# A change to a kernel

A Trainium2 kernel in Tile. Each change is traced through the code before it is run; then its result is given, and at the end why.

## The inputs

From the reference program:

~~~python
D_MODEL = 1024
BATCH = 1
SEQ = 256
DEPTH = 2
GRID_W = 64
CTX_LEN = 256
D_MIX = D_MODEL
POOL_WINDOWS = (2, 4, 8, 16)
POOL_GROUPS = len(POOL_WINDOWS)
POOL_WIDTH = D_MIX // 4
POOL_GC = POOL_WIDTH // POOL_GROUPS
HEAD_DIM = 64
N_HEADS = (D_MIX // 2) // HEAD_DIM
N_KV_HEADS = 2
GQA_GROUP = N_HEADS // N_KV_HEADS
ATTN_WIDTH = N_HEADS * HEAD_DIM
KV_WIDTH = N_KV_HEADS * HEAD_DIM
WINDOW = 128
BLOCK = 128
ROPE_BASE = 10000.0
FOUR_WIDTH = D_MIX - POOL_WIDTH - ATTN_WIDTH
FOUR_GROUPS = 4
FOUR_GC = FOUR_WIDTH // FOUR_GROUPS
POOL_OFF = 0
Q_OFF = POOL_OFF + POOL_WIDTH
K_OFF = Q_OFF + ATTN_WIDTH
V_OFF = K_OFF + KV_WIDTH
FOUR_OFF = V_OFF + KV_WIDTH
IN_WIDTH = FOUR_OFF + FOUR_WIDTH
N_EXPERT_GROUPS = 4
EXPERTS_PER_GROUP = 4
N_EXPERTS = N_EXPERT_GROUPS * EXPERTS_PER_GROUP
TOP_K_IN_GROUP = 2
D_EXPERT = D_MODEL // 2
EPS = 1e-6
NEG_INF = -1e30
kernel_name = "hybrid_pool_swa_fourier_hmoe_dit"
_drawn_inputs = setup_inputs
def setup_inputs(seed: int = 0) -> dict:
    key = jax.random.key(seed)
    ks = jax.random.split(key, 24)
    f32 = jnp.float32
    D = D_MODEL
    nrm = lambda k, shape, s: jax.random.normal(k, shape, f32) * s
    return {
        "x": nrm(ks[0], (BATCH, SEQ, D), 1.0),
        "c": nrm(ks[1], (BATCH, D), 1.0),
        "ctx": nrm(ks[2], (BATCH, CTX_LEN, D), 1.0),
        "c_ctx": nrm(ks[3], (D,), 1.0),
        "w_mod": nrm(ks[4], (DEPTH, D, 6 * D), 0.5 * D ** -0.5),
        "b_mod": nrm(ks[5], (DEPTH, 6 * D), 0.02),
        "norm1_g": 1.0 + nrm(ks[6], (DEPTH, D), 0.05),
        "w_in": nrm(ks[7], (DEPTH, D, IN_WIDTH), D ** -0.5),
        "q_norm_g": 1.0 + nrm(ks[8], (DEPTH, HEAD_DIM), 0.05),
        "k_norm_g": 1.0 + nrm(ks[9], (DEPTH, HEAD_DIM), 0.05),
        "attn_sink": nrm(ks[10], (DEPTH, N_HEADS), 0.5),
        "pool_w": nrm(ks[11], (DEPTH, POOL_GROUPS, POOL_GC, POOL_GC), POOL_GC ** -0.5),
        "pool_scale": 1.0 + nrm(ks[12], (DEPTH, POOL_WIDTH), 0.05),
        "four_w": nrm(ks[13], (DEPTH, FOUR_GROUPS, FOUR_GC, FOUR_GC), FOUR_GC ** -0.5),
        "w_out": nrm(ks[14], (DEPTH, D_MIX, D), D_MIX ** -0.5),
        "norm2_g": 1.0 + nrm(ks[15], (DEPTH, D), 0.05),
        "w_grp": nrm(ks[16], (DEPTH, D, N_EXPERT_GROUPS), D ** -0.5),
        "b_grp": nrm(ks[17], (DEPTH, N_EXPERT_GROUPS), 0.01),
        "w_rtr": nrm(ks[18], (DEPTH, D, N_EXPERTS), D ** -0.5),
        "b_rtr": nrm(ks[19], (DEPTH, N_EXPERTS), 0.01),
        "w_gate": nrm(ks[20], (DEPTH, N_EXPERTS, D, D_EXPERT), D ** -0.5),
        "w_up": nrm(ks[21], (DEPTH, N_EXPERTS, D, D_EXPERT), D ** -0.5),
        "w_down": nrm(ks[22], (DEPTH, N_EXPERTS, D_EXPERT, D), D_EXPERT ** -0.5),
    }
def setup_inputs(seed=0):
    import zlib
    import numpy as np
    out = dict(_drawn_inputs(seed))
    spreads = {}
    factors = {'norm1_g': 3.666,
     'q_norm_g': 8.0,
     'k_norm_g': 8.0,
     'attn_sink': 8.0,
     'pool_scale': 4.346,
     'b_grp': 64.0,
     'b_rtr': 36.299,
     'norm2_g': 3.112}
    for name, (base, spread) in spreads.items():
        noise = np.random.default_rng([zlib.crc32(name.encode()), seed]).standard_normal(out[name].shape)
        drawn = base * np.exp(spread * noise) if base else spread * noise
        out[name] = __import__('jax').numpy.asarray(drawn.astype(out[name].dtype))
    for name, factor in factors.items():
        out[name] = (out[name] * factor).astype(out[name].dtype)
    return out
~~~

## The kernel

This version passes the check below. Parts that the changes do not touch are left out, as marked.

~~~python
# ... lines 1 to 3 stand in the diff
import concourse.bacc as bacc
import concourse.bass as bass
import concourse.tile as tile
from concourse import mybir
from concourse.bass_utils import run_bass_kernel_spmd
F32 = mybir.dt.float32
F32R = mybir.dt.float32r
I32 = mybir.dt.int32
AF = mybir.ActivationFunctionType
ALU = mybir.AluOpType
AX = mybir.AxisListType
PSUM = bass.MemoryType.PSUM
P = 128
L = 2
D = 1024
KD = 8
N = 256
T = 512
# ... lines 22 to 24 left out
SCALE = 0.125
BIGNEG = -8e30
CAP = {0: 96, 1: 64}
PAR_BMOD, PAR_NG, PAR_WR, PAR_BR, PAR_PSC = 0, 96, 128, 448, 488
PAR_W = 492
CO_ID, CO_U, CO_ONE, CO_TOK, CO_SLOT, CO_DESC = 0, 128, 256, 384, 896, 908
CO_W = 912
MC_COS, MC_SIN, MC_MASK, MC_POOL, MC_DFT, MC_CB = 0, 128, 256, 512, 2560, 3584
MC_W = 3840
ML_G, ML_SINK, ML_PW, ML_FW = 0, 640, 648, 904
ML_W = 1032
def build(tc, ctx, a, cap=CAP):
    nc = tc.nc
    V, S, G, PE = nc.vector, nc.scalar, nc.gpsimd, nc.tensor
    cst = ctx.enter_context(tc.tile_pool(name="cst", bufs=1))
    ring = ctx.enter_context(tc.tile_pool(name="ring", bufs=5))
    ps = ctx.enter_context(tc.tile_pool(name="ps", bufs=2, space=PSUM))
    def acc():
        return ps.tile([P, 512], F32, tag="acc", name="acc", bufs=4)
    def aux():
        return ps.tile([P, 512], F32, tag="aux", name="aux", bufs=2)
    def tmp():
        return ps.tile([P, 512], F32, tag="tmp", name="tmp", bufs=2)
    def load(src):
        t = ring.tile([P, 4096], F32, tag="w", name="w")
        n = int(np.prod(src.shape[1:]))
        d = t[:, :n]
        if len(src.shape) == 3:
            d = d.rearrange("p (a b) -> p a b", a=src.shape[1])
        elif len(src.shape) == 4:
            d = d.rearrange("p (a b c) -> p a b c", a=src.shape[1], b=src.shape[2])
        nc.sync.dma_start(d, src)
# ... lines 57 to 69 stand in the diff
    tokid = co[:, CO_TOK:CO_TOK + T]
    slotid = co[:, CO_SLOT:CO_SLOT + 12]
    desc = co[:, CO_DESC:CO_DESC + 4]
    eps = cst.tile([P, 1], F32, name="eps")
    V.memset(eps, EPS)
    sc2 = c2
    S.activation(sc2, c2, AF.Silu)
    modT = [cst.tile([P, 48, 2], F32, name=f"modT{l}") for l in range(L)]
# ... lines 78 to 84 stand in the diff
            for kk in range(2):
                k = ch * 2 + kk
# ... lines 87 to 95 stand in the diff
            modT[l][:, st * 16:(st + 1) * 16, :].rearrange("p (j i) s -> p j i s", j=4),
            t.rearrange("p (i j s) -> p j i s", i=4, j=4)[:, :, :, 0:2],
            par[:, PAR_BMOD + l * 48 + st * 16:PAR_BMOD + l * 48 + (st + 1) * 16]
            .rearrange("p (j i) -> p j i", j=4)[:, :, :, None].to_broadcast([P, 4, 4, 2]),
            op=ALU.add)
        if st in (0, 2):
            i = st // 2
            sc = modT[l][:, 8:16, :] if i == 0 else modT[l][:, 32:40, :]
# ... lines 104 to 110 stand in the diff
            eng = (V, G)[k % 2]
            if k < 2:
                S.activation(part[k][:, :n], xT[:, k, :n], AF.Square)
            else:
# ... lines 115 to 120 stand in the diff
                PE.matmul(st[:, tt:tt + 1], part[j][:, tt * P:(tt + 1) * P], ones[:, 0:1],
                          start=(j == 0 and tt == 0), stop=(j == 1), skip_group_check=True)
        sd = pool.tile([P, 4], F32, tag="sd", name="sd")
# ... lines 124 to 134 stand in the diff
            V.tensor_tensor(hT[:, k, :n], xT[:, k, :n], rb[:, :n], op=ALU.mult)
            for s in range(nt // 2):
                sl = hT[:, k, s * N:(s + 1) * N]
                if s:
                    S.activation(sl, sl, AF.Identity, bias=sh[:, k, s:s + 1], scale=s1[l][i][:, k, s:s + 1])
# ... lines 140 to 158 stand in the diff
        for half in range(2):
# ... lines 160 to 165 stand in the diff
                        PE.matmul(qa[tt], lhs, w[:, kk, 0:512], start=(k == 0), stop=(k == KD - 1))
                    PE.matmul(ka[tt // 2][:, (tt % 2) * 256:(tt % 2) * 256 + 256], lhs, w[:, kk, 512:768],
                              start=(k == 0 and tt % 2 == 0), stop=(k == KD - 1), skip_group_check=True)
        for tt in range(nt):
            S.copy(pt[:, tt, 0:512], qa[tt])
        for i in range(2):
# ... lines 172 to 177 stand in the diff
                PE.matmul(fa[tt], hT[:, k, tt * P:(tt + 1) * P], w[:, k, :], start=(k == 0), stop=(k == KD - 1))
        for tt in range(nt):
            S.copy(pf[:, tt, :], fa[tt])
        kT = pool.tile([P, 2, T], F32, name="kT")
        qT = pool.tile([P, 4, T], F32, name="qT")
        for tt in range(4):
            lo = 0 if tt < nt else 8
            nh = 10 - lo
            sq = pool.tile([P, 640], F32, tag="s640", name="sqk", bufs=3)
            src = pt[:, tt, lo * 64:640]
            S.activation(sq[:, lo * 64:640], src, AF.Square)
            ss = pool.tile([P, 10], F32, tag="ss", name="ss", bufs=2)
            V.tensor_reduce(ss[:, lo:10], sq[:, lo * 64:640].rearrange("p (h c) -> p h c", c=64),
                            axis=AX.X, op=ALU.add)
            S.activation(ss[:, lo:10], ss[:, lo:10], AF.Sqrt, bias=eps, scale=1.0 / 64)
            rq = pool.tile([P, 10], F32, tag="rq", name="rq", bufs=2)
            V.reciprocal(rq[:, lo:10], ss[:, lo:10])
            qn = pool.tile([P, 640], F32, tag="s640", name="qn", bufs=3)
            V.tensor_tensor(qn[:, lo * 64:640].rearrange("p (h c) -> p h c", c=64),
                            src.rearrange("p (h c) -> p h c", c=64),
                            rq[:, lo:10, None].to_broadcast([P, nh, 64]), op=ALU.mult)
            kd = pool.tile([P, 2, 2, 64], F32, tag="kd", name="kd", bufs=1)
            if tt < 2:
                V.tensor_tensor(qn, qn, gqk, op=ALU.mult)
                t1 = pool.tile([P, 640], F32, tag="s640", name="t1", bufs=3)
                cosb = mc[:, MC_COS + tt * 64:MC_COS + tt * 64 + 64]
                V.tensor_tensor(t1.rearrange("p (h c) -> p h c", c=64), qn.rearrange("p (h c) -> p h c", c=64),
                                cosb[:, None, :].to_broadcast([P, 10, 64]), op=ALU.mult)
                t2 = pool.tile([P, 640], F32, tag="s640", name="t2", bufs=3)
                qv = qn.rearrange("p (h r x c) -> p h r x c", h=10, r=2, x=2)
                tv = t2.rearrange("p (h r x c) -> p h r x c", h=10, r=2, x=2)
                sv = mc[:, MC_SIN + tt * 64:MC_SIN + tt * 64 + 64].rearrange("p (r x c) -> p r x c", r=2, x=2)
                for x in range(2):
                    V.tensor_tensor(tv[:, :, :, x, :], qv[:, :, :, 1 - x, :],
                                    sv[:, None, :, x, :].to_broadcast([P, 10, 2, 16]), op=ALU.mult)
# ... lines 213 to 226 stand in the diff
                transpose(t[:, h * P:(h + 1) * P], kd[:, h].rearrange("p a c -> p (a c)"))
            S.copy(kT[:, :, tt * P:(tt + 1) * P], t[:, 0:256].rearrange("p (h c) -> p h c", h=2))
            if tt < nt:
                t = tmp()
                for c in range(4):
# ... lines 232 to 325 stand in the diff
                y = aux() if half == 0 else acc()
                for i, mk in enumerate(((0, 1, 6, 7), (2, 3, 4, 5))[half]):
                    PE.matmul(y[:, :n], w[:, i, d * P:(d + 1) * P], mixT[:, mk, :n], start=(i == 0), stop=(i == 3))
                for s in range(nt // 2):
# ... lines 330 to 346 stand in the diff
        def new(name, *shape):
            return pool.tile([P] + list(shape), F32, name=name)
        def b4(x, m):
            return x[:, :, None].to_broadcast([P, nt, m])
        lg = new("lg", nt, 20)
        V.tensor_tensor(lg, lp[:, :nt * 20].rearrange("p (t c) -> p t c", t=nt),
                        par[:, PAR_BR + l * 20:PAR_BR + (l + 1) * 20][:, None, :].to_broadcast([P, nt, 20]), op=ALU.add)
        dbc = desc[:, None, :].to_broadcast([P, nt, 4])
        def first_max(x, name):
            m = new(name + "m", nt)
            V.tensor_reduce(m, x, axis=AX.X, op=ALU.max)
            e = new(name + "e", nt, 4)
            V.tensor_tensor(e, x, b4(m, 4), op=ALU.is_equal)
            V.tensor_tensor(e, e, dbc, op=ALU.mult)
            w = new(name + "w", nt)
            V.tensor_reduce(w, e, axis=AX.X, op=ALU.max)
# ... lines 363 to 365 left out
        def softmax_z(x, m, name):
            d = new(name + "d", nt, 4)
            V.tensor_tensor(d, x, b4(m, 4), op=ALU.subtract)
            S.activation(d, d, AF.Exp)
            z = new(name + "z", nt)
            V.tensor_reduce(z, d, axis=AX.X, op=ALU.add)
            r = new(name + "r", nt)
            V.reciprocal(r, z)
# ... lines 374 to 376 left out
        le = new("le", nt, 16)
        V.tensor_tensor(le.rearrange("p t (g j) -> p t g j", g=4),
                        lg[:, :, 4:20].rearrange("p t (g j) -> p t g j", g=4),
                        og[:, :, :, None].to_broadcast([P, nt, 4, 4]), op=ALU.mult)
        ls = new("ls", nt, 4)
        V.tensor_reduce(ls, le.rearrange("p t (g j) -> p t j g", g=4), axis=AX.X, op=ALU.add)
        ml_, o1, w1 = first_max(ls, "a")
        ls2 = new("ls2", nt, 4)
        V.scalar_tensor_tensor(ls2, o1, -3e38, ls, op0=ALU.mult, op1=ALU.add)
        _, o2, w2 = first_max(ls2, "b")
        M = [new(f"M{i}", nt, 16) for i in range(3)]
        for i, o in enumerate((o1, o2)):
            V.tensor_tensor(M[i].rearrange("p t (g j) -> p t g j", g=4),
# ... lines 390 to 396 stand in the diff
                          start=(t2 == 0), stop=(t2 == tt))
        R = new("R", 2, nt)
        J = new("J", 2, nt)
        for i in range(2):
            t = new(f"rm{i}", nt, 16)
            V.tensor_tensor(t, rk[:, :nt * 16].rearrange("p (t c) -> p t c", t=nt), M[i], op=ALU.mult)
            V.tensor_reduce(R[:, i, :], t, axis=AX.X, op=ALU.add)
            V.tensor_scalar(J[:, i, :], (w1, w2)[i], -1.0, 4.0, op0=ALU.mult, op1=ALU.add)
        vec = rp.tile([P, 4, nt], F32, name="vec")
        gs = vec[:, 0:2, :]
        V.scalar_tensor_tensor(gs, J, 64.0, R, op0=ALU.mult, op1=ALU.add)
        if l == 0:
            hb = new("hb", 2, nt)
            V.tensor_scalar(hb, R, 64.0, None, op0=ALU.is_ge)
            t = new("jb", 2, nt)
            V.tensor_scalar(t, J, -32.0, 192.0, op0=ALU.mult, op1=ALU.add)
            V.tensor_tensor(t, t, hb, op=ALU.mult)
            V.tensor_tensor(gs, gs, t, op=ALU.add)
        gq = new("gq", nt)
        V.tensor_scalar(gq, wg, -float(W), 4.0 * W, op0=ALU.mult, op1=ALU.add)
        V.tensor_tensor(gs, gs, gq[:, None, :].to_broadcast([P, 2, nt]), op=ALU.add)
        ov = new("ov", 2, nt)
        V.tensor_scalar(ov, R, float(cap[l]), None, op0=ALU.is_ge)
        V.scalar_tensor_tensor(gs, ov, -1e6, gs, op0=ALU.mult, op1=ALU.add)
        _, pg = softmax_z(gl, mg, "sg")
        el, rl = softmax_z(ls, ml_, "sl")
        t = new("e2t", nt, 4)
        V.tensor_tensor(t, el, o2, op=ALU.mult)
        pe2 = new("pe2", nt)
        V.tensor_reduce(pe2, t, axis=AX.X, op=ALU.add)
        V.tensor_tensor(pe2, pe2, rl, op=ALU.mult)
        den = new("den", nt)
        V.tensor_tensor(den, rl, pe2, op=ALU.add)
        rden = new("rden", nt)
        V.reciprocal(rden, den)
        V.tensor_tensor(rl, rl, pg, op=ALU.mult)
        V.tensor_tensor(pe2, pe2, pg, op=ALU.mult)
        V.tensor_tensor(vec[:, 2, :], rl, rden, op=ALU.mult)
        V.tensor_tensor(vec[:, 3, :], pe2, rden, op=ALU.mult)
        h2 = [rp.tile([P, nt, D], F32R, name=f"h2{x}") for x in "hl"]
        for tt in range(nt):
            for i in range(2):
                t = tmp()
                for c in range(4):
                    transpose(t[:, c * P:(c + 1) * P], hT[:, i * 4 + c, tt * P:(tt + 1) * P])
                hi = h2[0][:, tt, i * 512:(i + 1) * 512]
                S.copy(hi, t)
                V.tensor_tensor(h2[1][:, tt, i * 512:(i + 1) * 512], t, hi.bitcast(F32), op=ALU.subtract)
        wov = new("wov", 2, nt)
        V.tensor_tensor(wov, ov, vec[:, 2:4, :], op=ALU.mult)
        gov = hp.tile([P, nt, 16], F32, name="gov")
        V.tensor_tensor(gov, M[0], b4(wov[:, 0, :], 16), op=ALU.mult)
        V.tensor_tensor(M[1], M[1], b4(wov[:, 1, :], 16), op=ALU.mult)
        V.tensor_tensor(gov, gov, M[1], op=ALU.add)
        anyv = new("anyv", 1)
        V.tensor_reduce(anyv, ov, axis=AX.XY, op=ALU.add)
        ap_ = tmp()
        PE.matmul(ap_[:, 0:1], ones, anyv, start=True, stop=True)
        flag = hp.tile([P, 1], I32, name="flag")
        V.tensor_copy(flag, ap_[:, 0:1])
        return hT, h2, vec, gov, flag
    def overflow(l, nt, hT, gov, flag, pool):
        n = nt * P
        fv = nc.values_load(flag[0:1, 0:1], min_val=0, max_val=4096,
                            skip_runtime_bounds_check_because="a count of at most 1024 pairs")
        with tc.If(fv > 0):
            for e in range(16):
                q, j = divmod(e, 4)
                aT = pool.tile([P, 4, T], F32, tag="oa", name="oa", bufs=1)
                for m, src in enumerate((a["wg"], a["wu"])):
                    w = pool.tile([P, KD, DE], F32, tag="ow", name="ow", bufs=1)
                    for ch in range(4):
                        nc.sync.dma_start(w[:, 2 * ch:2 * ch + 2, :], src[l, q, ch][:, :, j, :])
                    for f in range(4):
                        g = acc()
                        for k in range(KD):
                            PE.matmul(g[:, :n], w[:, k, f * P:(f + 1) * P], hT[:, k, :n],
                                      start=(k == 0), stop=(k == KD - 1))
                        if m == 0:
                            S.activation(aT[:, f, :n], g[:, :n], AF.Silu)
# ... lines 477 to 482 left out
                for tt in range(nt):
                    for hf in range(2):
                        y = acc()
                        for f in range(4):
                            PE.matmul(y, aT[:, f, tt * P:(tt + 1) * P], wd[:, hf, f // 2, f % 2, :],
                                      start=(f == 0), stop=(f == 3))
                        ya = pool.tile([P, 512], F32, tag="ya", name="ya", bufs=1)
                        V.tensor_scalar(ya, y, gov[:, tt, e:e + 1], None, op0=ALU.mult)
                        t = tmp()
# ... lines 492 to 498 left out
    def experts(l, nt, h2, vec, pool, last):
# ... lines 500 to 525 left out
        def slots(q):
            SS = pool.tile([P, nst, n], F32R, tag="SS", name="SS", bufs=2)
            gt = pool.tile([P, nst], F32, tag="gt", name="gt", bufs=2)
            for st in range(nst):
                sid = slotid[:, q * nst + st:q * nst + st + 1]
                g2 = pool.tile([P, 2], F32, tag="g2", name="g2", bufs=2)
                for i in range(2):
                    t = pool.tile([P, n], F32, tag="sj", name="sj", bufs=2)
                    V.scalar_tensor_tensor(t, bc[:, i, :n], sid, bc[:, 2 + i, :n], op0=ALU.is_equal, op1=ALU.mult,
                                           accum_out=g2[:, i:i + 1])
                V.tensor_tensor(gt[:, st:st + 1], g2[:, 0:1], g2[:, 1:2], op=ALU.add)
                t = pool.tile([P, n], F32, tag="sj", name="sj", bufs=2)
                V.tensor_scalar(t, bc[:, 0, :n], sid, None, op0=ALU.is_equal)
                V.scalar_tensor_tensor(SS[:, st, :], bc[:, 1, :n], sid, t, op0=ALU.is_equal, op1=ALU.add)
            return SS, gt
        def tiles(k, last_k, lhs, w, out):
            seq = []
            for pr in range(2):
                for e in range(2):
                    j = 2 * pr + e
                    seq.append((out[pr][e * 64:(e + 1) * 64, :], lhs[:, j * 64:(j + 1) * 64], w[:, j, :]))
# ... lines 547 to 550 left out
            for o, lh, r in seq:
                PE.matmul(o, lh, r, start=(k == 0), stop=last_k, skip_group_check=True)
        XT = gather(0)
        bc = pool.tile([P, 4, T], F32, name="bc")
        for v in range(4):
            bp = tmp()
            for tt in range(nt):
                dg = pool.tile([P, P], F32, tag="dg", name="dg", bufs=2)
                V.tensor_scalar(dg, ident, vec[:, v, tt:tt + 1], None, op0=ALU.mult)
                PE.matmul(bp[:, tt * P:(tt + 1) * P], ones, dg, start=True, stop=True)
            S.copy(bc[:, v, :n], bp[:, :n])
        for q in range(4):
            ga = [acc() for _ in range(nst)]
            for ch in range(4):
                w = load(a["wg"][l, q, ch])
                for kk in range(2):
                    k = ch * 2 + kk
                    tiles(k, k == KD - 1, XT[:, k, :], w[:, kk], ga)
            sg = []
            for st in range(nst):
                t = pool.tile([P, DE], F32, tag="sg", name="sg", bufs=3)
                S.activation(t, ga[st], AF.Silu)
                sg.append(t)
            ua = [acc() if i < nst - 2 else aux() for i in range(nst)]
            for ch in range(4):
                w = load(a["wu"][l, q, ch])
                for kk in range(2):
                    k = ch * 2 + kk
                    tiles(k, k == KD - 1, XT[:, k, :], w[:, kk], ua)
# ... lines 580 to 583 left out
            for st in range(nst):
                V.scalar_tensor_tensor(sg[st], ua[st], gt[:, st:st + 1], sg[st], op0=ALU.mult, op1=ALU.mult)
                tp = tmp()
                for f in range(4):
                    transpose(tp[:, f * P:(f + 1) * P], sg[st][:, f * P:(f + 1) * P])
                V.tensor_copy(aT[:, :, st * P:(st + 1) * P], tp.rearrange("p (f t) -> p f t", f=4))
            def down(hf):
                da = [acc() if hf == 0 or i < nst - 2 else aux() for i in range(nst)]
# ... lines 592 to 597 left out
            def split(da):
                oh = pool.tile([P, nst, 512], F32R, tag="oh", name="oh", bufs=1)
                ol = pool.tile([P, nst, 512], F32R, tag="ol", name="ol", bufs=1)
                for st in range(nst):
                    S.copy(oh[:, st, :], da[st])
                    V.tensor_tensor(ol[:, st, :], da[st], oh[:, st, :].bitcast(F32), op=ALU.subtract)
                return oh, ol
            def combine(hf, parts):
                for kk in range(4):
                    k = hf * 4 + kk
                    y = tmp()
                    i = 0
                    for st in range(nst):
                        for o in parts:
                            PE.matmul(y[:, :n], o[:, st, kk * P:(kk + 1) * P], SS[:, st, :], start=(i == 0),
                                      stop=(i == 2 * nst - 1))
                            i += 1
                    for s in range(nt // 2):
                        V.scalar_tensor_tensor(xT[:, k, s * N:(s + 1) * N], y[:, s * N:(s + 1) * N],
                                               modT[l][:, 40 + k, s:s + 1], xT[:, k, s * N:(s + 1) * N],
                                               op0=ALU.mult, op1=ALU.add)
                    if last and q == 3:
                        nc.scalar.dma_start(a["out"][:, k, :], xT[:, k, 0:N])
            d0 = down(0)
            p0 = split(d0)
# ... lines 623 to 645 stand in the diff
                experts(l, nt, h2, vec, pool, l == L - 1)
def constants():
    f = np.float32
    co = np.zeros((P, CO_W), f)
    co[:, CO_ID:CO_ID + P] = np.eye(P)
    co[:, CO_U:CO_U + P] = np.triu(np.ones((P, P)), 1)
    co[:, CO_ONE:CO_ONE + P] = 1.0
    co[:, CO_TOK:CO_TOK + T] = np.arange(1, T + 1)
    co[:, CO_SLOT:CO_SLOT + 12] = np.arange(12)[None, :] * P + np.arange(P)[:, None]
    co[:, CO_DESC:CO_DESC + 4] = [4, 3, 2, 1]
    mc = np.zeros((P, MC_W), f)
    tok = np.arange(N)
    inv = (f(1.0) / (f(10000.0) ** (np.arange(0, 32, 2, dtype=f) / f(32)))).astype(f)
    ar = (tok // 64).astype(f)[:, None] * inv
    ac = (tok % 64).astype(f)[:, None] * inv
    ang = np.concatenate([ar, ar, ac, ac], axis=-1)
# ... lines 662 to 664 left out
    for t in range(2):
        mc[:, MC_COS + t * 64:MC_COS + (t + 1) * 64] = cos[t * P:(t + 1) * P]
        mc[:, MC_SIN + t * 64:MC_SIN + (t + 1) * 64] = sin[t * P:(t + 1) * P]
    ok = [pp[None, :] <= pp[:, None], pp[None, :] >= pp[:, None]]
    for t in range(2):
        mc[:, MC_MASK + t * P:MC_MASK + (t + 1) * P] = np.where(ok[t], 0.0, BIGNEG)
    at = np.zeros((2, P, 4, N))
    for g, win in enumerate((2, 4, 8, 16)):
        lo = np.clip(tok - win // 2, 0, N - 1)
        hi = np.clip(tok + win // 2 - 1, 0, N - 1)
        m = ((tok[:, None] >= lo[None, :]) & (tok[:, None] <= hi[None, :])) / (hi - lo + 1.0)[None, :]
        at[:, :, g, :] = (m - np.eye(N)).reshape(2, P, N)
    mc[:, MC_POOL:MC_POOL + 2048] = at.transpose(1, 0, 2, 3).reshape(P, 2048)
    ph = 2 * np.pi * ((tok[:, None] * tok[None, :]) % N) / N
    df = np.concatenate([np.cos(ph), np.sin(ph)], axis=1) / 16.0
    mc[:, MC_DFT:MC_DFT + 1024] = df.reshape(2, P, 512).transpose(1, 0, 2).reshape(P, 1024)
    c64 = np.arange(64)
    ph = 2 * np.pi * ((c64[:, None] * c64[None, :]) % 64) / 64
    for w, m in enumerate((np.cos(ph) / 8.0, -np.sin(ph) / 8.0)):
        for h in range(2):
            mc[h * 64:(h + 1) * 64, MC_CB + w * P + h * 64:MC_CB + w * P + (h + 1) * 64] = m
    return co, mc
def kernel(x, c, ctx, c_ctx, w_mod, b_mod, norm1_g, w_in, q_norm_g, k_norm_g, attn_sink,
# ... lines 688 to 693 left out
    def rows(v):
        return v.reshape(v.shape[:-1] + (KD, P)).swapaxes(-1, -2)
    arrays = {}
    arrays["xT"] = C(np.concatenate([x[0], ctx[0]], 0).T.reshape(KD, P, T).transpose(1, 0, 2))
    c2 = np.concatenate([c, c_ctx[None], np.zeros((30, D), f)], 0)
    arrays["c2"] = C(c2.T.reshape(KD, P, 32).transpose(1, 0, 2))
    arrays["w_mod"] = C(A(w_mod).reshape(L, 4, 2, P, 3, 2048).transpose(0, 4, 1, 3, 2, 5))
    wi = A(w_in).reshape(L, KD, P, 1280)
    arrays["w_qkv"] = C(wi[..., 256:1024].reshape(L, 2, 4, P, 768).transpose(0, 1, 3, 2, 4))
    arrays["w_pf"] = C(np.concatenate([wi[..., 0:256], wi[..., 1024:1280]], -1).transpose(0, 2, 1, 3))
    arrays["w_out"] = C(np.stack([A(w_out).reshape(L, KD, P, D)[:, i].transpose(0, 2, 1, 3)
                                  for i in ([0, 1, 6, 7], [2, 3, 4, 5])], 1))
    for nm, w in (("wg", w_gate), ("wu", w_up)):
        arrays[nm] = C(A(w).reshape(L, 4, 4, 4, 2, P, DE).transpose(0, 1, 3, 5, 4, 2, 6))
# ... lines 708 to 710 left out
    ng = np.stack([A(norm1_g), A(norm2_g)], 1).reshape(L, 2, KD, P).transpose(3, 0, 1, 2).reshape(P, 32)
    wr = np.concatenate([A(w_grp), A(w_rtr)], -1).reshape(L, KD, P, 20).transpose(2, 0, 1, 3).reshape(P, 320)
    br = np.broadcast_to(np.concatenate([A(b_grp), A(b_rtr)], -1).reshape(1, 40), (P, 40))
    psc = A(pool_scale).reshape(L, 2, P).transpose(2, 0, 1).reshape(P, 4)
    arrays["par"] = C(np.concatenate([bm, ng, wr, br, psc], 1))
    ml = []
    for l in range(L):
# ... lines 718 to 723 left out
        ml.append(np.concatenate([np.broadcast_to(g, (P, 640)),
                                  np.broadcast_to(A(attn_sink)[l][None], (P, 8)),
                                  pw.reshape(P, 256), fw], 1))
    arrays["ml"] = C(np.stack(ml))
    arrays["co"], arrays["mc"] = constants()
# ... lines 729 to 731 left out
    aps["out"] = nc.dram_tensor("out", (P, KD, N), F32, kind="ExternalOutput").ap()
    with tile.TileContext(nc) as tc, ExitStack() as es:
        build(tc, es, aps)
    r = run_bass_kernel_spmd(nc, [arrays], core_ids=[0])
    o = np.asarray(r.results[0]["out"])
    return o.transpose(2, 1, 0).reshape(1, N, D)
~~~

## The check

Each version is built for the chip and then run in the instruction-level simulator with its race detector on. The run must end, and the outputs must be finite and agree with the reference within bounds. A version can fail by a data race, a semaphore race, a deadlock, NaN or inf, wrong values, a read of memory that it has not written, or a refusal by the build. The simulator fills memory that was never written with NaN and refuses most reads of bytes that still belong to an earlier tile. Tile gives a tile its slot at its first write; tiles of one tag take their slots in the order in which the code first writes them, while other ready work may be reordered; a deadlock over slots is found when the kernel is built.

## Change 1, to the kernel above

~~~diff
--- before.py
+++ after.py
@@ -1,3 +1,4 @@
+import itertools
 import math
 from contextlib import ExitStack
 import numpy as np
@@ -57,13 +58,13 @@
         return d
     c2 = cst.tile([P, KD, 32], F32, name="c2")
     nc.sync.dma_start(c2, a["c2"])
+    par = cst.tile([P, PAR_W], F32, name="par")
+    nc.sync.dma_start(par, a["par"])
+    co = cst.tile([P, CO_W], F32, name="co")
+    nc.sync.dma_start(co, a["co"])
     xT = cst.tile([P, KD, T], F32, name="xT")
-    par = cst.tile([P, PAR_W], F32, name="par")
-    nc.scalar.dma_start(par, a["par"])
-    co = cst.tile([P, CO_W], F32, name="co")
-    nc.scalar.dma_start(co, a["co"])
-    for k in range(KD):
-        nc.scalar.dma_start(xT[:, k, :], a["xT"][:, k, :])
+    for k in range(0, KD, 4):
+        nc.sync.dma_start(xT[:, k:k + 4, :], a["xT"][:, k:k + 4, :])
     ident = co[:, CO_ID:CO_ID + P]
     upper = co[:, CO_U:CO_U + P]
     ones = co[:, CO_ONE:CO_ONE + P]
@@ -78,7 +79,7 @@
     s1 = [[cst.tile([P, KD, 2], F32, name=f"s{l}{i}") for i in range(2)] for l in range(L)]
     def transpose(out, in_):
         PE.transpose(out, in_, ident)
-    def mod_stretch(l, st, pool, nb=5):
+    def mod_stretch(l, st, pool):
         m = aux()
         for ch in range(4):
             w = load(a["w_mod"][l, st, ch])
@@ -87,9 +88,12 @@
                 for j in range(4):
                     PE.matmul(m[32 * j:32 * j + 32, :], sc2[:, k, :], w[:, kk, j * 512:(j + 1) * 512],
                               start=(k == 0), stop=(k == KD - 1), skip_group_check=True)
-        ms = pool.tile([P, 512], F32, tag="s512", name="ms", bufs=nb)
+                yield
+        ms = pool.tile([P, 512], F32, tag="ob", name="ms", bufs=1)
         S.copy(ms, m)
-        t = tmp()
+        yield
+        yield
+        t = aux()
         for i in range(4):
             transpose(t[:, i * P:(i + 1) * P], ms[:, i * P:(i + 1) * P])
         V.tensor_tensor(
@@ -104,7 +108,7 @@
             g = par[:, PAR_NG + (l * 2 + i) * 8:PAR_NG + (l * 2 + i) * 8 + 8]
             V.scalar_tensor_tensor(s1[l][i], sc, 1.0, g[:, :, None].to_broadcast([P, KD, 2]),
                                    op0=ALU.add, op1=ALU.mult)
-    def norm(l, i, nt, pool, nb, hp):
+    def stats(nt, pool, nb):
         n = nt * P
         part = [pool.tile([P, T], F32, tag="nacc", name=f"nacc{j}", bufs=2) for j in range(2)]
         for k in range(KD):
@@ -115,6 +119,7 @@
                 sq = pool.tile([P, T], F32, tag="s512", name="sq", bufs=nb)
                 S.activation(sq[:, :n], xT[:, k, :n], AF.Square)
                 eng.tensor_tensor(part[k % 2][:, :n], part[k % 2][:, :n], sq[:, :n], op=ALU.add)
+        yield
         st = tmp()
         for j in range(2):
             for tt in range(nt):
@@ -124,11 +129,15 @@
         S.activation(sd[:, :nt], st[:, :nt], AF.Sqrt, bias=eps, scale=1.0 / D)
         rs = pool.tile([P, 4], F32, tag="rs", name="rs")
         V.reciprocal(rs[:, :nt], sd[:, :nt])
+        yield
         rb = tmp()
         for tt in range(nt):
             dg = pool.tile([P, P], F32, tag="dg", name="dg", bufs=2)
             V.tensor_scalar(dg, ident, rs[:, tt:tt + 1], None, op0=ALU.mult)
             PE.matmul(rb[:, tt * P:(tt + 1) * P], ones, dg, start=True, stop=True)
+        yield rb
+    def norm(l, i, nt, hp, rb):
+        n = nt * P
         hT = hp.tile([P, KD, T], F32, tag="hT", name="hT", bufs=1)
         sh = modT[l][:, 0:8, :] if i == 0 else modT[l][:, 24:32, :]
         for k in range(KD):
@@ -140,19 +149,30 @@
                 else:
                     V.tensor_scalar(sl, sl, s1[l][i][:, k, s:s + 1], sh[:, k, s:s + 1],
                                     op0=ALU.mult, op1=ALU.add)
-        return hT
-    def mixers(l, pool, fill):
+            yield hT
+    def merge(main, *fillers):
+        fill = itertools.chain(*fillers)
+        out = None
+        for out in main:
+            next(fill, None)
+        for _ in fill:
+            pass
+        return out
+    def drain(g):
+        out = None
+        for out in g:
+            pass
+        return out
+    def mixers(l, pool, rb, fillers):
         nt = 4 if l == 0 else 2
         n = nt * P
         ml = pool.tile([P, ML_W], F32, name="ml")
-        nc.scalar.dma_start(ml, a["ml"][l])
         mc = pool.tile([P, MC_W], F32, name="mc")
-        nc.scalar.dma_start(mc, a["mc"])
         gqk = ml[:, ML_G:ML_G + 640]
         sink = ml[:, ML_SINK:ML_SINK + 8]
-        hT = norm(l, 0, 4, pool, 5, pool)
         nsink = pool.tile([P, 8], F32, name="nsink")
         V.tensor_scalar(nsink, sink, -1.0, None, op0=ALU.mult)
+        hgen = norm(l, 0, 4, pool, rb)
         pt = pool.tile([P, 4, 768], F32, name="pt")
         qa = [acc() for _ in range(nt)]
         ka = [aux() for _ in range(2)]
@@ -160,6 +180,7 @@
             w = load(a["w_qkv"][l, half])
             for kk in range(4):
                 k = half * 4 + kk
+                hT = next(hgen)
                 for tt in range(4):
                     lhs = hT[:, k, tt * P:(tt + 1) * P]
                     if tt < nt:
@@ -172,6 +193,8 @@
             V.tensor_copy(pt[:, 2 * i:2 * i + 2, 512:768], ka[i].rearrange("p (t c) -> p t c", t=2))
         pf = pool.tile([P, 4, 512], F32, name="pf")
         w = load(a["w_pf"][l])
+        nc.sync.dma_start(ml, a["ml"][l])
+        nc.sync.dma_start(mc, a["mc"])
         fa = [acc() for _ in range(nt)]
         for k in range(KD):
             for tt in range(nt):
@@ -213,14 +236,14 @@
                 V.tensor_tensor(kd, t1[:, 512:640].rearrange("p (h c) -> p h c", c=64)[:, :, None, :].to_broadcast([P, 2, 2, 64]),
                                 t2[:, 512:640].rearrange("p (h c) -> p h c", c=64)[:, :, None, :].to_broadcast([P, 2, 2, 64]),
                                 op=ALU.add)
-                qr = pool.tile([P, 512], F32, tag="s512", name="qr", bufs=5)
+                qr = pool.tile([P, 512], F32, tag="s512", name="qr", bufs=4)
                 V.tensor_tensor(qr, t1[:, 0:512], t2[:, 0:512], op=ALU.add)
             else:
                 V.tensor_tensor(kd, qn[:, 512:640].rearrange("p (h c) -> p h c", c=64)[:, :, None, :].to_broadcast([P, 2, 2, 64]),
                                 gqk[:, 512:640].rearrange("p (h c) -> p h c", c=64)[:, :, None, :].to_broadcast([P, 2, 2, 64]),
                                 op=ALU.mult)
                 if tt < nt:
-                    qr = pool.tile([P, 512], F32, tag="s512", name="qr", bufs=5)
+                    qr = pool.tile([P, 512], F32, tag="s512", name="qr", bufs=4)
                     V.tensor_tensor(qr, qn[:, 0:512], gqk[:, 0:512], op=ALU.mult)
             t = tmp()
             for h in range(2):
@@ -232,94 +255,145 @@
                     transpose(t[:, c * P:(c + 1) * P], qr[:, c * P:(c + 1) * P])
                 S.copy(qT[:, :, tt * P:(tt + 1) * P], t.rearrange("p (h c) -> p h c", h=4))
         mixT = pool.tile([P, KD, T], F32, tag="hT", name="mixT", bufs=1)
-        for tt in list(range(2)) + list(range(2, nt)):
+        def scores(tt, c):
             k0 = 0 if tt < 2 else 2
             nk = 4 - k0
-            o = aux()
-            sums = pool.tile([P, 8], F32, tag="sums", name="sums", bufs=2)
-            nm = pool.tile([P, 8], F32, tag="nm", name="nm", bufs=2)
-            mx = pool.tile([P, 8], F32, tag="mx", name="mx", bufs=2)
-            for c in range(4):
+            kv = c // 2
+            sp = [acc(), acc()]
+            for e in range(2):
+                PE.matmul(sp[e][:, :nk * P], qT[e * 64:(e + 1) * 64, c, tt * P:(tt + 1) * P],
+                          kT[e * 64:(e + 1) * 64, kv, k0 * P:T], start=True, stop=True)
+            sums, nm, mx = soft[tt]
+            for e in range(2):
+                if tt < 2:
+                    blk = sp[e][:, (1 - tt) * P:(2 - tt) * P]
+                    V.tensor_tensor(blk, blk, mc[:, MC_MASK + tt * P:MC_MASK + (tt + 1) * P], op=ALU.add)
+                V.tensor_reduce(mx[:, 2 * c + e:2 * c + e + 1], sp[e][:, :nk * P], axis=AX.X, op=ALU.max)
+            V.scalar_tensor_tensor(nm[:, 2 * c:2 * c + 2], mx[:, 2 * c:2 * c + 2], -SCALE,
+                                   nsink[:, 2 * c:2 * c + 2], op0=ALU.mult, op1=ALU.min)
+            prs = []
+            for e in range(2):
+                h = 2 * c + e
+                pr = pool.tile([P, 512], F32, tag="s512", name="pr", bufs=4)
+                S.activation(pr[:, :nk * P], sp[e][:, :nk * P], AF.Exp, bias=nm[:, h:h + 1], scale=SCALE,
+                             accum_out=sums[:, h:h + 1])
+                prs.append(pr)
+            return prs
+        def attend():
+            todo = [(tt, c) for tt in range(nt) for c in range(4)]
+            for tt in range(nt):
+                soft[tt] = [pool.tile([P, 8], F32, tag=x, name=x, bufs=2) for x in ("sums", "nm", "mx")]
+                if tt:
+                    break
+            live = {}
+            for x in todo[:2]:
+                live[x] = scores(*x)
+                yield
+            ob = None
+            for i, (tt, c) in enumerate(todo):
+                k0 = 0 if tt < 2 else 2
+                nk = 4 - k0
                 kv = c // 2
-                sp = [acc(), acc()]
+                if c == 0:
+                    o = aux()
+                prs = live.pop((tt, c))
+                pTs = []
                 for e in range(2):
-                    PE.matmul(sp[e][:, :nk * P], qT[e * 64:(e + 1) * 64, c, tt * P:(tt + 1) * P],
-                              kT[e * 64:(e + 1) * 64, kv, k0 * P:T], start=True, stop=True)
-                for e in range(2):
-                    if tt < 2:
-                        blk = sp[e][:, (1 - tt) * P:(2 - tt) * P]
-                        V.tensor_tensor(blk, blk, mc[:, MC_MASK + tt * P:MC_MASK + (tt + 1) * P], op=ALU.add)
-                    V.tensor_reduce(mx[:, 2 * c + e:2 * c + e + 1], sp[e][:, :nk * P], axis=AX.X, op=ALU.max)
-                V.scalar_tensor_tensor(nm[:, 2 * c:2 * c + 2], mx[:, 2 * c:2 * c + 2], -SCALE,
-                                       nsink[:, 2 * c:2 * c + 2], op0=ALU.mult, op1=ALU.min)
+                    t = tmp()
+                    for m in range(nk):
+                        transpose(t[:, m * P:(m + 1) * P], prs[e][:, m * P:(m + 1) * P])
+                    pT = pool.tile([P, 512], F32, tag="pT", name="pT", bufs=2)
+                    if e:
+                        S.copy(pT[:, :nk * P], t[:, :nk * P])
+                    else:
+                        V.tensor_copy(pT[:, :nk * P], t[:, :nk * P])
+                    pTs.append(pT)
+                yield
+                if i + 2 < len(todo):
+                    t2, c2_ = todo[i + 2]
+                    if t2 not in soft:
+                        soft[t2] = [pool.tile([P, 8], F32, tag=x, name=x, bufs=2) for x in ("sums", "nm", "mx")]
+                    live[(t2, c2_)] = scores(t2, c2_)
+                    yield
+                if ob is not None:
+                    back(*ob)
+                    ob = None
                 for e in range(2):
                     h = 2 * c + e
-                    pr = pool.tile([P, 512], F32, tag="s512", name="pr", bufs=5)
-                    S.activation(pr[:, :nk * P], sp[e][:, :nk * P], AF.Exp, bias=nm[:, h:h + 1], scale=SCALE,
-                                 accum_out=sums[:, h:h + 1])
-                    t = tmp()
-                    for i in range(nk):
-                        transpose(t[:, i * P:(i + 1) * P], pr[:, i * P:(i + 1) * P])
-                    pT = pool.tile([P, 512], F32, tag="s512", name="pT", bufs=5)
-                    V.tensor_copy(pT[:, :nk * P], t[:, :nk * P])
-                    for i in range(nk):
-                        PE.matmul(o[:, h * 64:(h + 1) * 64], pT[:, i * P:(i + 1) * P],
-                                  pt[:, k0 + i, 640 + kv * 64:640 + (kv + 1) * 64], start=(i == 0), stop=(i == nk - 1))
-            es = pool.tile([P, 8], F32, tag="es", name="es", bufs=2)
-            V.tensor_tensor(es, nm, sink, op=ALU.add)
-            S.activation(es, es, AF.Exp)
-            V.tensor_tensor(es, es, sums, op=ALU.add)
-            rd = pool.tile([P, 8], F32, tag="rd", name="rd", bufs=2)
-            V.reciprocal(rd, es)
-            ob = pool.tile([P, 512], F32, tag="s512", name="ob", bufs=5)
-            V.tensor_tensor(ob.rearrange("p (h c) -> p h c", c=64), o.rearrange("p (h c) -> p h c", c=64),
-                            rd[:, :, None].to_broadcast([P, 8, 64]), op=ALU.mult)
+                    for m in range(nk):
+                        PE.matmul(o[:, h * 64:(h + 1) * 64], pTs[e][:, m * P:(m + 1) * P],
+                                  pt[:, k0 + m, 640 + kv * 64:640 + (kv + 1) * 64], start=(m == 0), stop=(m == nk - 1))
+                yield
+                if c == 3:
+                    sums, nm, mx = soft[tt]
+                    es = pool.tile([P, 8], F32, tag="es", name="es", bufs=2)
+                    V.tensor_tensor(es, nm, sink, op=ALU.add)
+                    S.activation(es, es, AF.Exp)
+                    V.tensor_tensor(es, es, sums, op=ALU.add)
+                    rd = pool.tile([P, 8], F32, tag="rd", name="rd", bufs=2)
+                    V.reciprocal(rd, es)
+                    obt = pool.tile([P, 512], F32, tag="ob", name="ob", bufs=1)
+                    V.tensor_tensor(obt.rearrange("p (h c) -> p h c", c=64), o.rearrange("p (h c) -> p h c", c=64),
+                                    rd[:, :, None].to_broadcast([P, 8, 64]), op=ALU.mult)
+                    ob = (tt, obt)
+            yield
+            yield
+            back(*ob)
+            yield
+        def back(tt, obt):
             t = tmp()
             for c in range(4):
-                transpose(t[:, c * P:(c + 1) * P], ob[:, c * P:(c + 1) * P])
+                transpose(t[:, c * P:(c + 1) * P], obt[:, c * P:(c + 1) * P])
             S.copy(mixT[:, 2:6, tt * P:(tt + 1) * P], t.rearrange("p (h c) -> p h c", h=4))
-        zT = [pool.tile([P, T], F32, tag="nacc", name=f"zT{c}", bufs=2) for c in range(2)]
-        at = mc[:, MC_POOL:MC_POOL + 2048].rearrange("p (t g c) -> p t g c", t=2, g=4)
-        for s in range(nt // 2):
-            z = aux()
+        soft = {}
+        def pooling():
+            zT = [pool.tile([P, T], F32, tag="nacc", name=f"zT{c}", bufs=2) for c in range(2)]
+            at = mc[:, MC_POOL:MC_POOL + 2048].rearrange("p (t g c) -> p t g c", t=2, g=4)
+            for s in range(nt // 2):
+                z = aux()
+                for c in range(2):
+                    for t2 in range(2):
+                        for g in range(2):
+                            PE.matmul(z[g * 64:(g + 1) * 64, c * 256:(c + 1) * 256],
+                                      pf[:, 2 * s + t2, (2 * c + g) * 64:(2 * c + g + 1) * 64],
+                                      at[:, t2, 2 * c + g, :], start=(t2 == 0), stop=(t2 == 1), skip_group_check=True)
+                yield
+                for c in range(2):
+                    S.copy(zT[c][:, s * N:(s + 1) * N], z[:, c * N:(c + 1) * N])
             for c in range(2):
-                for t2 in range(2):
-                    for g in range(2):
-                        PE.matmul(z[g * 64:(g + 1) * 64, c * 256:(c + 1) * 256],
-                                  pf[:, 2 * s + t2, (2 * c + g) * 64:(2 * c + g + 1) * 64],
-                                  at[:, t2, 2 * c + g, :], start=(t2 == 0), stop=(t2 == 1), skip_group_check=True)
+                y = aux()
+                PE.matmul(y[:, :n], ml[:, ML_PW + c * P:ML_PW + (c + 1) * P], zT[c][:, :n], start=True, stop=True)
+                V.tensor_scalar(mixT[:, c, :n], y[:, :n], par[:, PAR_PSC + l * 2 + c:PAR_PSC + l * 2 + c + 1], None,
+                                op0=ALU.mult)
+                yield
+        def fourier():
+            mbd = pool.tile([P, 2, 2, P], F32, name="mbd")
+            V.memset(mbd, 0.0)
+            mp = aux()
+            for w_ in range(2):
+                for c in range(2):
+                    PE.matmul(mp[:, (w_ * 2 + c) * 64:(w_ * 2 + c + 1) * 64],
+                              mc[:, MC_CB + w_ * P:MC_CB + (w_ + 1) * P], ml[:, ML_FW + c * 64:ML_FW + (c + 1) * 64],
+                              start=True, stop=True)
+            for hh in range(2):
+                V.tensor_copy(mbd[hh * 64:(hh + 1) * 64, :, :, hh * 64:(hh + 1) * 64],
+                              mp[hh * 64:(hh + 1) * 64, 0:256].rearrange("p (w c o) -> p w c o", w=2, c=2))
+            dft = mc[:, MC_DFT:MC_DFT + 1024].rearrange("p (t c) -> p t c", t=2)
             for c in range(2):
-                S.copy(zT[c][:, s * N:(s + 1) * N], z[:, c * N:(c + 1) * N])
-        for c in range(2):
-            y = aux()
-            PE.matmul(y[:, :n], ml[:, ML_PW + c * P:ML_PW + (c + 1) * P], zT[c][:, :n], start=True, stop=True)
-            V.tensor_scalar(mixT[:, c, :n], y[:, :n], par[:, PAR_PSC + l * 2 + c:PAR_PSC + l * 2 + c + 1], None,
-                            op0=ALU.mult)
-        mbd = pool.tile([P, 2, 2, P], F32, name="mbd")
-        V.memset(mbd, 0.0)
-        mp = aux()
-        for w_ in range(2):
-            for c in range(2):
-                PE.matmul(mp[:, (w_ * 2 + c) * 64:(w_ * 2 + c + 1) * 64],
-                          mc[:, MC_CB + w_ * P:MC_CB + (w_ + 1) * P], ml[:, ML_FW + c * 64:ML_FW + (c + 1) * 64],
-                          start=True, stop=True)
-        for hh in range(2):
-            V.tensor_copy(mbd[hh * 64:(hh + 1) * 64, :, :, hh * 64:(hh + 1) * 64],
-                          mp[hh * 64:(hh + 1) * 64, 0:256].rearrange("p (w c o) -> p w c o", w=2, c=2))
-        gT = pool.tile([P, 2, 2, T], F32, name="gT")
-        dft = mc[:, MC_DFT:MC_DFT + 1024].rearrange("p (t c) -> p t c", t=2)
-        for s in range(nt // 2):
-            for c in range(2):
-                g = aux()
-                for t2 in range(2):
-                    PE.matmul(g, pf[:, 2 * s + t2, 256 + c * P:256 + (c + 1) * P], dft[:, t2, :],
-                              start=(t2 == 0), stop=(t2 == 1))
-                S.copy(gT[:, :, c, s * N:(s + 1) * N], g.rearrange("p (w t) -> p w t", w=2))
-        for c in range(2):
-            y = aux()
-            for w_ in range(2):
-                PE.matmul(y[:, :n], mbd[:, w_, c, :], gT[:, w_, c, :n], start=(w_ == 0), stop=(w_ == 1))
-            S.copy(mixT[:, 6 + c, :n], y[:, :n])
+                gT = pool.tile([P, 2, T], F32, tag="gT", name="gT", bufs=1)
+                for s in range(nt // 2):
+                    g = aux()
+                    for t2 in range(2):
+                        PE.matmul(g, pf[:, 2 * s + t2, 256 + c * P:256 + (c + 1) * P], dft[:, t2, :],
+                                  start=(t2 == 0), stop=(t2 == 1))
+                    yield
+                    S.copy(gT[:, :, s * N:(s + 1) * N], g.rearrange("p (w t) -> p w t", w=2))
+                yield
+                y = aux()
+                for w_ in range(2):
+                    PE.matmul(y[:, :n], mbd[:, w_, c, :], gT[:, w_, :n], start=(w_ == 0), stop=(w_ == 1))
+                S.copy(mixT[:, 6 + c, :n], y[:, :n])
+                yield
         def project(half):
             w = load(a["w_out"][l, half])
             for d in range(KD):
@@ -330,17 +404,25 @@
                     V.scalar_tensor_tensor(xT[:, d, s * N:(s + 1) * N], y[:, s * N:(s + 1) * N],
                                            modT[l][:, 16 + d, s:s + 1], xT[:, d, s * N:(s + 1) * N],
                                            op0=ALU.mult, op1=ALU.add)
-        fill(0)
-        project(0)
-        fill(1)
-        project(1)
-    def route(l, nt, rp, hp, pool):
+                yield
+        merge(attend(), pooling(), fourier(), fillers[0], project(0), *fillers[1:])
+        return project(1)
+    def route(l, nt, rp, hp, pool, before, filler):
         W = 384 if l == 0 else 256
         n = nt * P
-        hT = norm(l, 1, nt, pool, 3, hp)
+        drain(before)
+        sg = stats(nt, pool, 3)
+        next(sg)
+        for _ in range(4):
+            next(filler, None)
+        next(sg)
+        for _ in range(2):
+            next(filler, None)
+        rb = next(sg)
+        next(filler, None)
         wr = par[:, PAR_WR + l * 160:PAR_WR + (l + 1) * 160].rearrange("p (k c) -> p k c", k=KD)
-        lp = aux()
-        for k in range(KD):
+        lp = acc()
+        for k, hT in enumerate(norm(l, 1, nt, hp, rb)):
             for tt in range(nt):
                 PE.matmul(lp[:, tt * 20:(tt + 1) * 20], hT[:, k, tt * P:(tt + 1) * P], wr[:, k, :],
                           start=(k == 0 and tt == 0), stop=(k == KD - 1), skip_group_check=True)
@@ -390,7 +472,9 @@
                             og[:, :, :, None].to_broadcast([P, nt, 4, 4]),
                             o[:, :, None, :].to_broadcast([P, nt, 4, 4]), op=ALU.mult)
         V.tensor_tensor(M[2], M[0], M[1], op=ALU.add)
-        rk = aux()
+        for _ in range(3):
+            next(filler, None)
+        rk = acc()
         for tt in range(nt):
             for t2 in range(tt + 1):
                 PE.matmul(rk[:, tt * 16:(tt + 1) * 16], upper if t2 == tt else ones, M[2][:, t2, :],
@@ -623,23 +707,25 @@
             d1 = down(1)
             combine(0, p0)
             combine(1, split(d1))
+    with tc.tile_pool(name="first", bufs=1) as pool:
+        sg = stats(4, pool, 4)
+        next(sg)
+        next(sg)
+        rb = next(sg)
+        drain(mod_stretch(0, 0, pool))
     for l in range(L):
         nt = 4 if l == 0 else 2
         with tc.tile_pool(name=f"mix{l}", bufs=1) as pool:
+            if l == 1:
+                rb = drain(stats(4, pool, 4))
+            fl = [mod_stretch(l, 1, pool), mod_stretch(l, 2, pool)]
             if l == 0:
-                mod_stretch(0, 0, pool)
-            def fill(i, l=l, pool=pool):
-                if i == 0:
-                    mod_stretch(l, 1, pool)
-                if i == 1:
-                    mod_stretch(l, 2, pool)
-                    if l == 0:
-                        mod_stretch(1, 0, pool)
-            mixers(l, pool, fill)
+                fl.append(mod_stretch(1, 0, pool))
+            drain(mixers(l, pool, rb, fl))
         with tc.tile_pool(name=f"rt{l}", bufs=1) as rp:
             with tc.tile_pool(name=f"rh{l}", bufs=1) as hp:
                 with tc.tile_pool(name=f"rr{l}", bufs=1) as pool:
-                    hT, h2, vec, gov, flag = route(l, nt, rp, hp, pool)
+                    hT, h2, vec, gov, flag = route(l, nt, rp, hp, pool, iter(()), iter(()))
                 with tc.tile_pool(name=f"ov{l}", bufs=1) as pool:
                     overflow(l, nt, hT, gov, flag, pool)
             with tc.tile_pool(name=f"ex{l}", bufs=1) as pool:
~~~

### Trace

1. Inventory, in diff order.
- `import itertools` is added.
- `par`, `co` and `xT` loads move to the sync queue, with `xT` in two pieces of four k rows.
- `mod_stretch` becomes a generator. `ms` takes tag "ob" with 1 buffer, and `t` moves from tag "tmp" to tag "aux".
- `norm` splits into `stats` (yields None, None, `rb`) and `norm` (yields `hT` per k). `merge` and `drain` are new.
- `mixers` drops the two scalar-queue loads of `ml` and `mc` at its head. They reappear on sync after `load(a["w_pf"][l])`.
- The qkv loop takes `hT = next(hgen)`.
- `qr` drops to 4 buffers of tag s512.
- Attention becomes the generators `scores`, `attend` and `back`, with tags pT (2) and ob (1).
- Pooling and Fourier become generators, and `gT` becomes [P, 2, T] with 1 buffer.
- `project` yields.
- `route` takes `before` and `filler`, and `lp` and `rk` use acc.
- The driver adds pool "first" and drains everything.

2. Loads. `for k in range(0, KD, 4)` gives k = 0 and 4, so rows 0:4 and 4:8 of `xT` are written. That covers all 8. `par` and `co` are traced before any reader (`ident`, `eps` and later). These are plain copies on an HWDGE queue, and Tile places the waits. Nothing is lost here.

3. Pool "first". `stats(4, pool, 4)` is started by `next(sg)`: squares and sums into `part[0]` and `part[1]`. The second `next` runs the `st` matmuls, the Sqrt and the reciprocal. The third builds `rb` in a tmp bank and yields it. Then `drain(mod_stretch(0, 0, pool))` runs. Could it take the bank of `rb`? Its tiles are `m = aux()` and `t = aux()`, so the tmp tag is untouched and `rb` survives. Pool closing frees only SBUF tiles such as `dg`, which the traced matmuls already read. `rb` lives in `ps`.

4. `modT[0]` columns 0:16 and `s1[0][0]` are written by this stretch (st = 0, i = 0) before `norm` reads `sh = modT[l][:, 0:8, :]`. For l = 1, `fl.append(mod_stretch(1, 0, pool))` is drained by `merge` in layer 0. Every source is written first.

5. Is `mixers` itself a generator, with its body delayed? Its yields are all inside nested functions (`scores` has none; `attend`, `pooling`, `fourier` and `project` have them). The body therefore runs at the call and returns `project(1)`, a generator which `drain` walks. So the trace order of its statements is their text order.

6. Head of `mixers`, in that order:
- `ml = pool.tile([P, ML_W], F32, name="ml")`
- `mc = pool.tile(...)`
- `sink = ml[:, ML_SINK:ML_SINK + 8]`
- `V.tensor_scalar(nsink, sink, -1.0, None, op0=ALU.mult)`

Who writes columns 640 to 647 of `ml` before this VectorE read? In the old text `nc.scalar.dma_start(ml, a["ml"][l])` stood right after the tile call. That line is removed. The only remaining write is `nc.sync.dma_start(ml, a["ml"][l])`, placed after the whole qkv phase and after `w = load(a["w_pf"][l])`. In between lie `hgen`, `pt`, two trips of `half`, and the copies; none writes `ml`.

7. Could Tile reorder the DMA ahead of the read? Dependencies follow the traced order. The read comes first, so the later DMA is a write after a read, and is kept behind it. On the first trip, l = 0, `ml` has had no write at all, and hence no slot when it is read. The bytes at its address would be NaN fill or leftovers from pool "first". Nothing reissues `nsink` after the load. The read of an unwritten tile is thus met in layer 0 on every schedule. If it were let through, `nsink` would feed `op1=ALU.min` in `scores`, with NaN or a foreign value.

8. `mc` and `gqk`: the first real reads are in the `for tt in range(4)` rotation loop (`V.tensor_tensor(qn, qn, gqk...)`, `cosb`), which is traced after both DMAs. `gqk` at the head is only a view. The fault is confined to `nsink`.

9. qkv loop. `hgen` yields `hT` after row k is normalised, and the loop has k = 0, 1, ..., 7, so 8 `next` calls meet 8 yields. qa holds 4 acc banks, ka 2 aux, rb one tmp: 7 of 8 banks. All fit.

10. Space. In mix0, s512 loses 2 KiB and `gT` loses 4 KiB (8 to 4), while pT gains 4 KiB and ob gains 2 KiB. The net is zero, so the size of the mix pool stays as it was in the passing version. "first" is small: nacc 4, s512 8, dg 1 and ob 2 KiB.

11. Attention pipeline. `todo` has 16 entries at l = 0. `soft[0]` and `soft[1]` are created first, 2 buffers each. `scores` for tt = 2 is called at i = 6, where `soft[2]` is created. The tiles of tt = 0 were last used at i = 3 (c == 3), which is earlier, so the slots are free. s512 holds two live pairs: 4 buffers. At i the transposes of pair i are traced before `scores` of i + 2, so the ring turns.

12. Tag "ob" with 1 buffer. `obt` is written at c == 3, and its reader `back(*ob)` is traced an iteration later, with yields between where a filler may write `ms`. Does `ms` block `back`? `S.copy(ms, m)` waits for obt's release. `back` needs only PE and a tmp bank, whose earlier holders are freed by copies that do not depend on `ms`. Other ready work may pass, so no cycle shows from the printed lines. In the reverse case, `ms` is released by transposes into aux, where `m` has already been read out, so one bank is free beside `o`.

13. aux tag in `merge`: `o` plus one filler tile. `z` is written, then copied after a yield. At a new `o` (c == 0) the previous one has been read into `obt`, so two banks suffice.

14. `route` is passed `iter(())` for both new arguments. `next(filler, None)` gives None, and `rb = next(sg)` is the third yield. `lp` and `rk` in acc come after all other acc users have been read.

15. Weighing. The slot question of step 12 is only a possibility, while step 6 is certain: `nsink` reads `ml` before its only write, in layer 0. The forecast is a read of memory never written; a NaN reported later is the lesser alternative.

Verdict before the run: it reads memory that it has not written, or goes out of bounds (chance of passing: 3 in 100).

### Result

The version read memory that it had not written, or went out of bounds.

~~~text
RuntimeError: Attempt to read data for sbuf tensor ml_187 (id: 36) accessed memory that's potentially conflicting with
  - nacc1_86 (line 113, 
~~~

## Trying a fix

Step 6 of the trace found this. `ml_187` is the `ml` tile, read through `sink` for `nsink` before its DMA; `nacc1_86`, named with line 113, is `part[1]` of pool "first", whose bytes `ml` reuses. The message is cut after that. Moving the read below the DMA keeps the new load order.

~~~diff
--- before.py
+++ after.py
@@ -172,5 +172,4 @@
         sink = ml[:, ML_SINK:ML_SINK + 8]
         nsink = pool.tile([P, 8], F32, name="nsink")
-        V.tensor_scalar(nsink, sink, -1.0, None, op0=ALU.mult)
         hgen = norm(l, 0, 4, pool, rb)
         pt = pool.tile([P, 4, 768], F32, name="pt")
@@ -196,4 +195,5 @@
         nc.sync.dma_start(ml, a["ml"][l])
         nc.sync.dma_start(mc, a["mc"])
+        V.tensor_scalar(nsink, sink, -1.0, None, op0=ALU.mult)
         fa = [acc() for _ in range(nt)]
         for k in range(KD):
~~~

`nsink` is now computed after the only write of `ml` and before `scores`, its first reader. No tile, buffer or byte is added. The other views of `ml` and `mc` are read only after both DMAs. `ms` and `obt` still share the one buffer of "ob" while `o` and the fillers share two aux banks. The traced orders leave `back` free to run, so no cycle is expected. Chance of passing: 87 in 100.

The patched version passed the check.

The pass confirms that reading `sink` below the load of `ml` ends the refusal, and that "ob" and the aux banks, kept as they were, build and run. It says nothing of a chip, on which the patched version was not run. The patch cures the fault: `nsink` now depends on the DMA. It gives up nothing, since `nsink` cannot be right before that load, and `scores`, its first reader, comes later. No other place needs mending.

## Why change 1 failed

The deciding rule is the checker's, stated in the check: it refuses most reads of bytes that still belong to an earlier tile, this VectorE read of `ml` among them. Before the change, `nc.scalar.dma_start(ml, a["ml"][l])` stood above the `nsink` line, so the read depended on that load.

A chip would read stale bytes too. Whether the output would suffer is not run. `nm` is added both in the Exp bias and in `V.tensor_tensor(es, nm, sink, op=ALU.add)`, so a finite wrong `nsink` cancels in the quotient unless an exponential overflows or vanishes.

The trace in hindsight. The forecast was right, and step 6 decided it. Step 10 does not hold for mix0: "The net is zero". Its four items do cancel (-2, -4, +4, +2 KiB), but `stats` now runs in pool "first" at l = 0, so mix0 also loses `dg` (2 x 512 bytes), `sd` and `rs` and shrinks. Step 1 calls `scores` and `back` generators; neither has a `yield`, so of the three only `attend` is one. Step 12 says `back` needs only PE and a tmp bank; that holds for its transposes, which release `obt`, but `back` also ends in an `S.copy` into `mixT`. Step 2 lists `eps` as a reader of `par` or `co`; `V.memset(eps, EPS)` reads neither. Step 7 left open "NaN fill or leftovers"; the message settles it as another tile's bytes, at an address `ml` did have. The possibility kept open in step 12, `ms` and `obt` sharing one "ob" buffer, stands in the patched version too, which built and ran.

To carry over. When a load is moved later in a kernel, list every read of the tile through its views, small set-up operations such as a negated copy included, and check that each is still traced after the load.
